# A change to a kernel

A Trainium2 kernel in raw Bass. Each change is traced through the code before it is run; then its result is given, and at the end why.

## The inputs

From the reference program:

~~~python
D_MODEL = 1024
BATCH = 1
SEQ = 256
DEPTH = 1
RET_HEADS = 8
RET_DK = 64
RET_DV = 128
RET_CHUNK = 128
ROPE_BASE = 10000.0
SB_HEADS = 8
SB_DH = 64
SB_BLOCK = 128
PEER_HEADS = 8
N_KEYS = 128
N_EXPERTS = N_KEYS * N_KEYS
PEER_TOPK = 16
PEER_DKEY = 256
PEER_CHUNK = 128
EPS = 1e-6
RET_QK = RET_HEADS * RET_DK
RET_V = RET_HEADS * RET_DV
SB_W = SB_HEADS * SB_DH
IN_SIZES = (RET_QK, RET_QK, RET_V, RET_V, SB_W, SB_W, SB_W, D_MODEL, D_MODEL)
IN_WIDTH = sum(IN_SIZES)
DEPTH_2 = 2
CHUNK = 64
N_MIXERS = 2
N_A_LAYERS = (DEPTH_2 + 1) // 2
N_B_LAYERS = DEPTH_2 // 2
SGU_CHUNK = 2 * CHUNK
SGU_HALF = D_MODEL
SGU_GROUPS = 16
SGU_GROUP_DIM = SGU_HALF // SGU_GROUPS
RWKV_HEAD_DIM = 64
RWKV_HEADS = D_MODEL // RWKV_HEAD_DIM
DECAY_LORA = 64
AAA_LORA = 64
GATE_LORA = 160
GN_EPS = 64e-5
N_SHIFT_MIX = 6
FFN_DIM = 2816
CONV_WIDTH = 3
RMS_EPS = 1e-6
_drawn_inputs = setup_inputs
def setup_inputs(seed=0):
    out = dict(first_inputs(seed))
    for name, value in second_inputs(seed + 1).items():
        if name != "x":
            out[name + "_2"] = value
    return out
def setup_inputs(seed=0):
    import zlib
    import numpy as np
    out = dict(_drawn_inputs(seed))
    spreads = {}
    factors = {'ret_k_norm': 2.995,
     'ret_group_norm': 2.78,
     'sb_q_norm': 3.978,
     'sb_k_norm': 4.257,
     'sgu_b_in_2': 3.666,
     'sgu_g_v_2': 5.213,
     'rwkv_w1_2': 8.0,
     'rwkv_w2_2': 8.0,
     'rwkv_a0_2': 3.331,
     'rwkv_a1_2': 8.0,
     'rwkv_a2_2': 8.0,
     'rwkv_k_k_2': 3.266,
     'rwkv_ln_w_2': 3.01,
     'rwkv_ln_b_2': 7.784,
     'ffn_conv_b_2': 3.216}
    for name, (base, spread) in spreads.items():
        noise = np.random.default_rng([zlib.crc32(name.encode()), seed]).standard_normal(out[name].shape)
        drawn = base * np.exp(spread * noise) if base else spread * noise
        out[name] = __import__('jax').numpy.asarray(drawn.astype(out[name].dtype))
    for name, factor in factors.items():
        out[name] = (out[name] * factor).astype(out[name].dtype)
    return out
~~~

## The kernel

This version passes the check below. Parts that the changes do not touch are left out, as marked.

~~~python
import numpy as np
import concourse.bass as bass
from concourse import mybir
P = 128
D = 1024
KT = D // P
SEQ = 256
TC = SEQ // P
HEADS = 8
DK = 64
DV = 128
N_KEYS = 128
TOPK = 16
SLOTS = HEADS * TOPK
# ... lines 15 to 19 left out
EPS = 1e-6
GN_EPS = 64e-5
MASKED = -30000.0
# ... lines 23 to 28 stand in the diff
AX = mybir.AxisListType.X
RQ, RK, RV, SQ, SK, SV, RG, GA, GB = 0, 512, 1024, 2048, 2560, 3072, 3584, 4608, 5632
PROJ_W = 6656
CONST_PARTS = [("ident", 128), ("decay", HEADS * 256), ("cos", 64), ("sin", 64), ("stick_neg", 128),
# ... lines 33 to 35 left out
CONST_AT = {}
_at = 0
for _n, _w in CONST_PARTS:
    CONST_AT[_n] = (_at, _w)
    _at += _w
CONST_W = _at
# ... lines 42 to 47 left out
for _n, _w in PARAM_PARTS:
    PARAM_AT[_n] = _at
    _at += _w
# ... lines 51 to 56 stand in the diff
L_BSB = L_BRET + N_BRET
L_WOUT = L_BSB + N_BSB
L_WQ = L_WOUT + N_WOUT
L_PEER_END = L_WQ + N_WQ
L_SIN = L_PEER_END
L_WS = L_SIN + 4
L_SOUT = L_WS + 1
L_SGU_END = L_SOUT + 2
# ... lines 65 to 73 left out
        self.uses = [0] * 8
        self.at = {}
        self.next = 0
    def take(self, name):
        b = self.next
        self.next = (b + 1) % 8
        self.at[name] = (b, self.uses[b])
# ... lines 81 to 88 left out
    def sync(self):
        self.eng.wait_ge(self.sem, self.n)
# ... lines 91 to 93 left out
def build(nc, d_x, d_const, d_param, d_rows, d_ring, d_k12, d_u, d_v, d_up, d_down, d_brow, d_final, d_out, upto=99):
    plan = BankPlan()
    sems = {}
    def S(name):
        if name not in sems:
            sems[name] = nc.alloc_semaphore(name)
        return sems[name]
    base = (nc.sbuf_base + 31) // 32 * 32
    total = (nc.sbuf_base + nc.sbuf_bytes_remaining - base) // 4
    def view(name, at, shape, dt=F32):
        return nc.alloc_sbuf_tensor_at(name, [P] + list(shape), dt, offset=base + 4 * at)
    at = 0
# ... lines 106 to 113 left out
    const = keep("const", [CONST_W])
    param = keep("param", [PARAM_W])
    k12 = keep("k12", [2, 128])
    X = keep("X", [TC, D])
    XN = keep("XN", [TC, D])
# ... lines 119 to 124 stand in the diff
    at += 1536
    RING_AT = at
    ring = view("ring", RING_AT, [RING, SLOT_W])
    ARENA_AT = RING_AT + RING * SLOT_W
    BROW_W = 3072
    BROW_AT = total - BROW_W
    ARENA_W = BROW_AT - ARENA_AT
    DECAY_AT = CONST_AT["decay"][0]
    def C(name):
        a, w = CONST_AT[name]
        return const[:, a:a + w]
# ... lines 136 to 140 left out
    cos, sin = (C(n).rearrange("p (c f) -> p c f", c=TC) for n in ("cos", "sin"))
# ... lines 142 to 151 left out
    assert a <= total, (a, BROW_AT, ARENA_W, RING_AT, total)
    SP = view("SP", XN_AT, [4, 384])
    retT = view("retT", XT_AT, [HEADS, SEQ])
    mixT = view("mixT", XN_AT, [KT, SEQ])
    Y = proj[:, :, RQ:RQ + 1024]
    scr = proj[:, :, SQ:SQ + 1024]
# ... lines 158 to 169 stand in the diff
    top_i = view("top_i", a, [TC, 16, TOPK], U32)
    a += 512
    top_if = view("top_if", a, [TC, 16, TOPK])
    a += 512
    best = view("best", a, [TC, HEADS, TOPK])
    a += 256
    pos = view("pos", a, [TC, SLOTS], U32)
    a += 256
    pos12 = view("pos12", a, [2, TC, SLOTS], U32)
    a += 512
    pos12f = view("pos12f", a, [2, TC, SLOTS])
# ... lines 181 to 197 stand in the diff
    b_s = view("b_s", BROW_AT + 2048, [8, P])
    uT = view("uT", ARENA_AT, [KT, SEQ])
    vv = view("vv", ARENA_AT + 2048, [TC, D])
    yT = view("yT", ARENA_AT + 4096, [KT, SEQ])
    sq_junk = view("sq_junk", ARENA_AT + 6144, [TC, D])
# ... lines 203 to 227 left out
        view(n, kslot[i], [PAIRS, P]) for i, n in enumerate(("m_xd", "m_yd", "m_ex", "m_x2", "m_y2", "m_x4", "m_y4", "m_r")))
    ak, rb, rk_, btok, ktok = (
        view(n, w, [PAIRS, P]) for n, w in (("ak", XT_AT), ("rb", XT_AT + 1024), ("rk_", XN_AT), ("btok", XN_AT + 1024),
                                            ("ktok", ARENA_AT + 2048 * 5 + 1024)))
# ... lines 232 to 239 left out
    PS = [nc.alloc_psum_tensor(f"bank{b}", [P, 512], F32) for b in range(8)]
    filled = [S(f"bank{b}_filled") for b in range(8)]
    drained = [S(f"bank{b}_drained") for b in range(8)]
    ring_loaded = [S(f"ring{i}_loaded") for i in range(RING)]
    release = {}
    def wait_filled(eng, name):
        b, k = plan.at[name]
        eng.wait_ge(filled[b], k + 1)
        return PS[b]
    def wait_drained(eng, name):
        b, k = plan.at[name]
        eng.wait_ge(drained[b], k + 1)
    def drain(name, ins):
        ins.then_inc(drained[plan.at[name][0]], 1)
    def wait_x(eng, i):
        if i == 0:
            for c in range(TC):
                eng.wait_ge(S(f"x{c}_loaded"), 16)
# ... lines 258 to 265 left out
        else:
            eng.wait_ge(S("experts_added" if i == 2 else "ffn_added"), 4)
    def bc(ap, shape):
        return ap.to_broadcast([P] + list(shape))
    with nc.Block() as block:
        @block.tensor
        def _(pe):
# ... lines 273 to 405 left out
            for c in range(TC):
                for g in range(4):
                    o = fill(("ps", c, g))
                    for j in range(4):
# ... lines 410 to 469 stand in the diff
            pe.wait_ge(S("experts_added"), 4)
            for j in range(2):
                cols("su", L_SIN + j, j, XT)
            for j in range(2):
                rows("sv", L_SIN + 2 + j, j, XT)
# ... lines 475 to 490 left out
            def feed_forward(l):
                transposes_of_norm(3 + 2 * l)
                for b in range(8):
                    pe.wait_ge(drained[b], plan.uses[b])
# ... lines 495 to 497 left out
                def up(n, s, loaded, reuse):
                    if reuse is not None:
                        pe.wait_ge(S("up_used"), reuse)
                    pe.wait_ge(S(f"up{s}_loaded"), loaded)
# ... lines 502 to 508 left out
                def down(n, s, loaded, last=False):
                    pe.wait_ge(S("hT_ready"), n + 1 + base_)
                    pe.wait_ge(S(f"down{s}_loaded"), loaded)
# ... lines 512 to 690 left out
        def _(sp):
            def load(n):
# ... lines 693 to 696 left out
                sp.dma_start(ring[:, n % RING, :], d_ring[n]).then_inc(ring_loaded[n % RING], 16)
            for c in range(TC):
                sp.dma_start(X[:, c, :], d_x[c * P:(c + 1) * P, :]).then_inc(S(f"x{c}_loaded"), 16)
            sp.dma_start(const[:, :], d_const).then_inc(S("const_loaded"), 16)
            sp.dma_start(param[:, :], d_param).then_inc(S("param_loaded"), 16)
            sp.dma_start(qk_gain[:, :, :], d_rows).then_inc(S("gain_loaded"), 16)
            sp.dma_start(k12[:, :, :], d_k12).then_inc(S("k12_loaded"), 16)
# ... lines 704 to 736 stand in the diff
                        load(n)
            def feed_loads(l):
                def pair(n, s, free):
                    if free is not None:
                        sp.wait_ge(S("up_filled"), free)
                    sp.dma_start(ring[:, s, :], d_up[l][n]).then_inc(S(f"up{s}_loaded"), 16)
                    if free is not None:
                        sp.wait_ge(S("hT_used"), free)
                    sp.dma_start(ring[:, 2 + s, 0:2048], d_down[l][n]).then_inc(S(f"down{s}_loaded"), 16)
# ... lines 746 to 755 left out
            if upto >= 7:
                sp.wait_ge(S("up_filled"), FBLOCKS)
                sp.wait_ge(S("hT_used"), FBLOCKS)
                for n in range(L_R, L_END):
                    if n < L_R + RING:
                        sp.dma_start(ring[:, n % RING, :], d_ring[n]).then_inc(ring_loaded[n % RING], 16)
# ... lines 762 to 779 left out
            else:
                wait_x(sp, {1: 0, 2: 1, 3: 1, 4: 2, 5: 3, 6: 4, 7: 5}[upto])
                for c in range(TC):
                    sp.wait_ge(S(f"x{c}_loaded"), 16)
# ... lines 784 to 786 left out
        def _(act):
            A = nc.scalar.activation
            step = Steps(act, S("act_steps"))
            def norm_sums(i):
                wait_x(act, i)
                for c in range(TC):
                    A(XN[:, c, :], X[:, c, :], ACT.Square, accum_out=stat[:, 2 * i + c:2 * i + c + 1]).then_inc(S("norm_ss"), 1)
                act.wait_ge(S("norm_ms"), i + 1)
                A(stat[:, 16 + 2 * i:18 + 2 * i], stat[:, 16 + 2 * i:18 + 2 * i], ACT.Sqrt).then_inc(S("norm_sd"), 1)
            def norm_turned(i, gain):
                for b in (1, 3):
                    o = wait_filled(act, ("xt", i, b))
                    for m in range(2):
                        t = A(XT[:, 2 * b + m, :], o[:, m * SEQ:(m + 1) * SEQ], ACT.Copy, scale=col(gain, 2 * b + m))
                    drain(("xt", i, b), t)
            def copy(name, dst):
                o = wait_filled(act, name)
                drain(name, A(dst, o[:, :], ACT.Copy))
# ... lines 805 to 807 left out
            if upto >= 2:
                for s in range(4):
                    act.wait_ge(S("qk_ms"), s + 1)
                    A(stat[:, 128 + 16 * s:144 + 16 * s], stat[:, 128 + 16 * s:144 + 16 * s], ACT.Sqrt).then_inc(S("qk_sd"), 1)
            for j in range(7, 13):
                for c in range(TC):
                    o = wait_filled(act, ("proj", j, c))
                    drain(("proj", j, c), A(proj[:, c, j * 512:(j + 1) * 512], o[:, :], ACT.Silu if j < 9 else ACT.Sigmoid))
# ... lines 816 to 820 left out
            for h in range(HEADS):
                o = wait_filled(act, ("ry", h))
                drain(("ry", h), A(Y[:, :, h * DV:(h + 1) * DV], o[:, 0:256].rearrange("p (c e) -> p c e", c=TC), ACT.Copy))
            act.wait_ge(S("ret_ms"), 1)
            A(stat[:, 416:432], stat[:, 416:432], ACT.Sqrt).then_inc(S("ret_sd"), 1)
            for half in range(2):
                act.wait_ge(S("minus_abs_ready"), half + 1)
                step(A(SP[:, :, :], SP[:, :, :], ACT.Exp))
                A(SP[:, :, :], SP[:, :, :], ACT.Ln, bias=C("ones")[:, 0:1]).then_inc(S("ln_ready"), 1)
# ... lines 830 to 832 left out
                A(W[:, :, :], Z[:, :, :], ACT.Exp).then_inc(S("stick_w_ready"), 1)
            for b in (1, 3):
                o = wait_filled(act, ("rt", b))
                for m in range(2):
                    t = A(retT[:, 2 * b + m, :], o[:, m * SEQ:(m + 1) * SEQ], ACT.Copy, scale=col("ret_group_norm", 2 * b + m))
                drain(("rt", b), t)
            for b in (1, 3):
                copy(("mt", b), mixT[:, 2 * b:2 * b + 2, :])
            if upto < 3:
# ... lines 842 to 876 stand in the diff
            norm_turned(2, "norm_mix0")
            for b in range(4):
                o = wait_filled(act, ("su", b))
                for m in range(2):
                    t = A(uT[:, 2 * b + m, :], o[:, m * SEQ:(m + 1) * SEQ], ACT.Gelu, bias=col("b_u", 2 * b + m))
                drain(("su", b), t)
# ... lines 883 to 887 left out
            for c in range(TC):
                A(sq_junk[:, c, :], vv[:, c, :], ACT.Square, accum_out=stat[:, 432 + c:433 + c]).then_inc(S("vv_ss"), 1)
            act.wait_ge(S("vv_ms"), 1)
            A(stat[:, 434:436], stat[:, 434:436], ACT.Sqrt).then_inc(S("vv_sd"), 1)
            if upto < 6:
                return
            def feed_forward(l):
# ... lines 895 to 898 left out
                def block_(n, s, first):
# ... lines 900 to 902 left out
                    for j in range(4):
                        z = PS[2 * s + j // 2][:, (j % 2) * SEQ:(j % 2 + 1) * SEQ]
                        tap = lambda k: param[:, bass.ds(n * 16 + (at_ + 4 * j + k), 1)]
                        A(acc[:, s, j, :], z, ACT.Identity, scale=tap(2), bias=tap(3)).then_inc(S("tap2_ready"), 1)
                    act.wait_ge(S("gate_conv"), n + (base_ + 1))
                    A(gate[:, s, :, :], acc[:, s, 0:2, :], ACT.Silu).then_inc(S("silu_ready"), 1)
# ... lines 909 to 926 left out
            drain(("lw",), A(lora[0:64, 0, :], o[0:64, 0:SEQ], ACT.Tanh))
            o = wait_filled(act, ("la",))
            drain(("la",), A(lora[0:64, 1, :], o[0:64, 0:SEQ], ACT.Copy))
            o = wait_filled(act, ("lg",))
            A(lora[:, 2, :], o[:, 0:SEQ], ACT.Sigmoid)
            drain(("lg",), A(lora[0:32, 3, :], o[0:32, SEQ:2 * SEQ], ACT.Sigmoid))
            for name, dst, bias in (("w2", sgT, "w0"), ("a2", aaT, "a0")):
                for b in range(4):
# ... lines 935 to 937 left out
                    drain((name, b), t)
# ... lines 939 to 942 left out
            A(ssT[:, :, :], ssT[:, :, :], ACT.Sqrt).then_inc(S("kk_sd"), 1)
            act.wait_ge(S("cl_ready"), 1)
            A(decT[:, :, :], clT[:, :, :], ACT.Exp).then_inc(S("exp_ready"), 1)
            A(incT[:, :, :], clT[:, :, :], ACT.Exp, scale=-1.0).then_inc(S("exp_ready"), 1)
            act.wait_ge(S("cl_before_ready"), 1)
            A(sgT[:, :, :], sgT[:, :, :], ACT.Exp).then_inc(S("exp_ready"), 1)
# ... lines 949 to 967 left out
        def _(ve):
            V = nc.vector
            step = Steps(ve, S("dve_steps"))
# ... lines 971 to 1036 left out
            for h in range(HEADS):
# ... lines 1038 to 1041 left out
                drain(("rs", h), V.tensor_tensor(PT[:, h % 2, SEQ:384], o[:, SEQ:384], decay[:, h, 0:P], ALU.mult))
# ... lines 1043 to 1053 left out
            V.tensor_scalar(stat[:, 416:432], stat[:, 400:416], 1.0 / DV, EPS, ALU.mult, ALU.add).then_inc(S("ret_ms"), 1)
# ... lines 1055 to 1061 left out
            for half in range(2):
                if half:
                    ve.wait_ge(S("stick_w_ready"), half)
                for h in range(4):
# ... lines 1066 to 1069 left out
                    drain(("zs", 4 * half + h), V.tensor_scalar(Z[:, h, P:2 * P], o[:, P:2 * P], DK ** -0.5, None, ALU.mult))
# ... lines 1071 to 1075 left out
                for h in range(4):
                    o = wait_filled(ve, ("cum", 4 * half + h))
                    drain(("cum", 4 * half + h), V.tensor_tensor(Z[:, h, :], Z[:, h, :], o[:, 0:384], ALU.subtract))
                wait_drained(ve, ("cum", 4 * half + 3))
                V.tensor_copy(stat[:, 480:481], C("ones")[:, 0:1]).then_inc(S("stick_log_ready"), 1)
                o = wait_filled(ve, ("sb", half))
                drain(("sb", half), V.tensor_copy(sbT[:, 2 * half:2 * half + 2, :], o[:, :].rearrange("p (m t) -> p m t", m=2)))
            for b in (0, 2):
# ... lines 1084 to 1086 left out
                drain(("rt", b), t)
# ... lines 1088 to 1090 left out
            for j in range(2):
                for c in range(TC):
                    o = wait_filled(ve, ("ya", j, c))
                    drain(("ya", j, c), V.tensor_tensor(Y[:, c, j * 512:(j + 1) * 512], o[:, :], proj[:, c, GA + j * 512:GA + (j + 1) * 512], ALU.mult))
            for j in range(2):
                for c in range(TC):
                    o = wait_filled(ve, ("yb", j, c))
                    t_ = tmp[:, c, j * 512:(j + 1) * 512]
                    drain(("yb", j, c), V.tensor_tensor(t_, o[:, :], proj[:, c, GB + j * 512:GB + (j + 1) * 512], ALU.mult))
# ... lines 1100 to 1103 left out
                copy(("mt", b), mixT[:, 2 * b:2 * b + 2, :].rearrange("p m t -> p (m t)"))
            add_to_x("wo")
            if upto < 3:
# ... lines 1107 to 1112 stand in the diff
                for m in range(n):
                    step.mark(V.max(val(m)[:, 0:8], src(m)))
                step.sync()
# ... lines 1116 to 1125 left out
                    step.mark(V.max_index(idx(m)[:, 8:16], val(m)[:, 8:16], src(m)))
                step.sync()
            for c in range(TC):
# ... lines 1129 to 1134 stand in the diff
                                     bc(v4[:, :, 1, :].unsqueeze(2), [HEADS, TOPK, TOPK]), ALU.add))
                flat = lambda h: cand[:, c, h, :, :].rearrange("p a b -> p (a b)")
                top16(HEADS, flat, lambda h: best[:, c, h, :], lambda h: pos[:, c, h * TOPK:(h + 1) * TOPK])
                step.mark(V.tensor_scalar(pos12[:, 0, c, :], pos[:, c, :], 4, None, ALU.logical_shift_right))
                step(V.tensor_scalar(pos12[:, 1, c, :], pos[:, c, :], TOPK - 1, None, ALU.bitwise_and))
                g4 = pick[:, 2, c, :].rearrange("p (h k) -> p h k", h=HEADS)
# ... lines 1141 to 1146 stand in the diff
                step.sync()
                for j in range(2):
                    o4 = oh[:, j, :, :].rearrange("p (h k) a -> p h k a", h=HEADS)
                    step.mark(V.tensor_tensor(o4, o4, bc(i4[:, :, j, :].unsqueeze(2), [HEADS, TOPK, TOPK]), ALU.mult))
# ... lines 1151 to 1195 stand in the diff
            norm_turned(2, "norm_mix0")
            ve.wait_ge(S("b_v_loaded"), 16)
            ve.wait_ge(S("b_s_loaded"), 16)
            for j in range(2):
                for c in range(TC):
                    o = wait_filled(ve, ("sv", j, c))
                    drain(("sv", j, c), V.tensor_tensor(vv[:, c, j * 512:(j + 1) * 512], o[:, :], b_v[:, j * 512:(j + 1) * 512], ALU.add))
            ve.wait_ge(ring_loaded[L_WS % RING], 16 * (L_WS // RING + 1))
            V.tensor_tensor(ws[:, :, :], ring[:, L_WS % RING, 0:2048].rearrange("p (g t) -> p g t", g=16), bc(C("up_to").unsqueeze(1), [16, P]), ALU.mult).then_inc(S("ws_ready"), 1)
            ve.wait_ge(S("vv_ss"), 2)
            V.tensor_scalar(stat[:, 434:436], stat[:, 432:434], 1.0 / D, EPS, ALU.mult, ALU.add).then_inc(S("vv_ms"), 1)
            ve.wait_ge(S("vv_sd"), 1)
            step(V.reciprocal(stat[:, 436:438], stat[:, 434:436]))
            for c in range(TC):
                V.tensor_scalar(vv[:, c, :], vv[:, c, :], stat[:, 436 + c:437 + c], None, ALU.mult).then_inc(S("vv_ready"), 1)
            for b in range(4):
                wait_drained(ve, ("su", b))
            for b in range(4):
# ... lines 1214 to 1218 left out
                drain(("sp", b), t)
# ... lines 1220 to 1260 left out
            for b in range(4):
                wait_drained(ve, ("xt", 4, b))
            step.mark(V.tensor_tensor(XX[:, :, 1:SEQ], XT[:, :, 0:SEQ - 1], XT[:, :, 1:SEQ], ALU.subtract))
            step(V.tensor_scalar(XX[:, :, 0:1], XT[:, :, 0:1], -1.0, None, ALU.mult))
            for n, (mu, after) in enumerate(((0, None), (2, None), (3, ("r", 3)), (1, ("k", 3)), (4, ("v", 1, 1)), (5, ("lw",)))):
                if after:
                    wait_filled(ve, after)
                for k in range(KT):
                    V.scalar_tensor_tensor(MX[n % 2][:, k, :], XX[:, k, :], col("mu", 8 * mu + k), XT[:, k, :], ALU.mult, ALU.add).then_inc(S("mix_ready"), 1)
# ... lines 1270 to 1314 left out
            for c in range(NRC):
# ... lines 1316 to 1336 left out
                def half_copy(b, name, dst):
                    o = wait_filled(ve, (name, c, b))
                    drain((name, c, b), V.tensor_copy(dst[:, 4 * b:4 * b + 4, :], quad(o)))
# ... lines 1340 to 1368 left out
                drain(("rhs", c), V.tensor_copy(rhs8[:, :, :], eight(o)))
                o = wait_filled(ve, ("u", c))
                drain(("u", c), V.tensor_copy(u8[:, :, :], eight(o)))
                wait_filled(ve, ("y_", c))
                o = wait_filled(ve, ("ds", c))
                drain(("ds", c), V.tensor_tensor(st8[:, :, :], eight(o), st8[:, :, :], ALU.add))
                wait_drained(ve, ("ds", c))
# ... lines 1376 to 1388 left out
            V.tensor_scalar(stat[:, 128:160], stat[:, 96:128], 1.0 / DK, GN_EPS, ALU.mult, ALU.add).then_inc(S("ys_ms"), 1)
# ... lines 1390 to 1401 left out
            for p in range(PAIRS):
# ... lines 1403 to 1408 left out
                drain(("yt", p), t)
# ... lines 1410 to 1415 left out
            ve.wait_ge(S("xn_ready"), 14)
            for c in range(TC):
# ... lines 1418 to 1423 stand in the diff
            nc.gpsimd.memset(starts[:, :], 1.0).then_inc(S("starts_ones"), 1)
            g.wait_ge(S("starts_ones"), 1)
# ... lines 1426 to 1431 left out
def _constants():
    out = np.zeros((P, CONST_W), np.float32)
    def put(name, a):
        at, w = CONST_AT[name]
# ... lines 1436 to 1460 left out
def _layout(inputs):
# ... lines 1462 to 1470 left out
    at = 0
# ... lines 1472 to 1482 left out
    ring = np.concatenate([
# ... lines 1484 to 1491 left out
    params += [column(f[f"rwkv_{n}_2"][0].reshape(-1)) for n in ("w0", "a0", "k_k", "k_a", "r_k")]
    for l in range(2):
        taps = np.concatenate([f["ffn_conv_w_2"][l], f["ffn_conv_b_2"][l][None]])
        params.append(taps.reshape(4, 2, FBLOCKS, 2, P).transpose(4, 2, 1, 3, 0).reshape(P, 176))
    params = np.concatenate(params, axis=1)
# ... lines 1497 to 1504 stand in the diff
    parity = lambda a: np.repeat(a, DK, axis=0)
    ln = [parity(f[f"rwkv_ln_{n}_2"][0].reshape(PAIRS, 2, DK).transpose(1, 0, 2).reshape(2, -1)) for n in "wb"]
    bs = parity(f["sgu_b_s_2"][0].reshape(8, 2, P).transpose(1, 0, 2).reshape(2, -1))
    brow = np.concatenate([wide(f["sgu_b_in_2"][0][D:]), ln[0], ln[1], bs], axis=1)
# ... lines 1509 to 1514 left out
def _program(nc, arrays, upto=99):
# ... lines 1516 to 1526 left out
~~~

## The check

Each version is built for the chip and then run in the instruction-level simulator with its race detector on. The run must end, and the outputs must be finite and agree with the reference within bounds. A version can fail by a data race, a semaphore race, a deadlock, NaN or inf, wrong values, a read of memory that it has not written, or a refusal by the build. The simulator fills memory that was never written with NaN and refuses most reads of bytes that still belong to an earlier tile. The race detector takes semaphore waits and drains, with what follows from them, as order. Queue order serves between TensorE's matmuls and transposes, except in the row-tile case below; on another engine it does not order a compute instruction's write after an earlier compute instruction's read, whatever the distance. It also counts as data races, when nothing orders them, two engines on one PSUM bank and 32-partition quadrant, reads included; two matmuls from different row tiles of one tiling mode into one bank and quadrant; and two Pool instructions in which different Q7 cores both read or both write the same 16 partitions, the cores being counted from each operand's start partition. A wait on an engine's compute instruction covers its earlier compute instructions. Most reads of SBUF or PSUM bytes last written under another tensor's name are refused, padding included.

## Change 1, to the kernel above

~~~diff
--- before.py
+++ after.py
@@ -23,6 +23,7 @@
 KNOCKED_OUT = -3.0e38
 DECAY_SCALE = -0.6065306597126334
 F32 = mybir.dt.float32
+F32R = mybir.dt.float32r
 U32 = mybir.dt.uint32
 ALU = mybir.AluOpType
 ACT = mybir.ActivationFunctionType
@@ -51,6 +52,7 @@
 PARAM_W = _at
 RING = 4
 SLOT_W = 4096
+ROWS_RING = 8
 N_WIN, N_BRET, N_BSB, N_WOUT, N_WQ = 13, 2, 1, 2, 4
 L_WIN = 0
 L_BRET = L_WIN + N_WIN
@@ -119,6 +121,7 @@
     XN_AT = at - TC * D
     XT = keep("XT", [KT, SEQ])
     XT_AT = at - KT * SEQ
+    QK_GAIN_AT = at
     qk_gain = keep("qk_gain", [4, DK])
     stat = keep("stat", [512])
     EXTRA_AT = at
@@ -158,12 +161,11 @@
     sbT = proj[:, 0, SQ:SQ + 1024].rearrange("p (m t) -> p m t", m=4)
     a = ARENA_AT
     qT = view("qT", a, [16, SEQ])
+    oh = view("oh", a, [2, SLOTS, TOPK])
     a += 4096
     sc = view("sc", a, [TC, 16, N_KEYS])
     a += 4096
     cand = view("cand", a, [TC, HEADS, TOPK, TOPK])
-    a += 4096
-    oh = view("oh", a, [2, SLOTS, TOPK])
     a += 4096
     top_v = view("top_v", a, [TC, 16, TOPK])
     a += 512
@@ -181,17 +183,27 @@
     a += 512
     pick = view("pick", a, [3, TC, SLOTS])
     a += 768
-    assert a <= BROW_AT, (a, BROW_AT, ARENA_W, RING_AT, total)
-    pickT = view("pickT", XN_AT, [3, SEQ])
-    gates = view("gates", RING_AT, [N_KEYS, SEQ])
+    HALF_TILES = N_KEYS // 2
+    EXP_ROUND, PICK_ROUND = 6, 7
+    table = view("table", RING_AT, [N_KEYS, SEQ])
     U_AT = RING_AT + N_KEYS * SEQ
-    u_ring = view("u_ring", U_AT, [2, 2, D])
-    onehot2 = view("onehot2", U_AT + 4096, [2, 4, N_KEYS])
-    onehot1 = view("onehot1", U_AT + 4096 + 1024, [2, 4, N_KEYS])
-    v_slots = [view("v_slot0", U_AT + 4096, [2, D])[:, :, :], const[:, DECAY_AT:DECAY_AT + 2048].rearrange("p (j n) -> p j n", j=2)]
-    assert U_AT + 4096 + 2048 <= total
-    act_h = view("act_h", EXTRA_AT, [2, SEQ])
-    aT = view("aT", EXTRA_AT + 512, [2, SEQ])
+    assert RING_AT + HALF_TILES * SEQ == ARENA_AT and a <= U_AT
+    rows_at = [U_AT + D * i for i in range(ROWS_RING - 1)] + [EXTRA_AT]
+    assert U_AT + D * (ROWS_RING - 1) <= total
+    rows_raw = [view(f"rows_raw{i}", w, [D]) for i, w in enumerate(rows_at)]
+    rows_lo = [view(f"rows_lo{i}", w, [D], F32R) for i, w in enumerate(rows_at)]
+    rows_hi = [view(f"rows_hi{i}", XT_AT + D * i, [D], F32R) for i in range(2)]
+    rows_hi_f = [t[:, :].bitcast(F32) for t in rows_hi]
+    x_hi = view("x_hi", XN_AT, [KT, SEQ], F32R)
+    x_hi_f = x_hi[:, :, :].bitcast(F32)
+    x_lo = view("x_lo", DECAY_AT, [KT, SEQ], F32R)
+    pickT = [view("keys1T", EXTRA_AT + D, [SEQ]), view("keys2T", EXTRA_AT + D + SEQ, [SEQ]), view("weightT", QK_GAIN_AT, [SEQ])]
+    keys2 = stat[:, 448:456].rearrange("p (s q) -> p s q", s=2)
+    onehot2 = view("onehot2", XN_AT, [2, 4, N_KEYS])
+    onehot1 = view("onehot1", XN_AT + 1024, [2, 4, N_KEYS])
+    a_hi = [view(f"a_hi{i}", XN_AT + SEQ * i, [SEQ], F32R) for i in range(2)]
+    a_hi_f = [t[:, :].bitcast(F32) for t in a_hi]
+    a_lo = [view(f"a_lo{i}", XN_AT + 512 + SEQ * i, [SEQ], F32R) for i in range(2)]
     b_v = view("b_v", BROW_AT, [D])
     ln_w = view("ln_w", BROW_AT + 1024, [PAIRS, DK])
     ln_b = view("ln_b", BROW_AT + 1536, [PAIRS, DK])
@@ -410,60 +422,77 @@
                         m = 4 * g + j
                         t = mm(o[:, j * P:(j + 1) * P], qT[:, m, c * P:(c + 1) * P], k12[:, m % 2, :], start=True, stop=True)
                     full(("ps", c, g), t)
+            for b in range(8):
+                used = plan.uses[b]
+                pe.wait_ge(drained[b], used)
+            pe.wait_ge(S("x_lo_ready"), 1)
+            def hidden(t, q, first):
+                o = PS[q % 4][:, 0:SEQ]
+                if not (first and q < 4):
+                    pe.wait_ge(S("hidden_used"), t - 3)
+                pe.wait_ge(S("u_hi_ready"), t + 1)
+                hi, lo = (w.rearrange("p (k e) -> p k e", k=KT) for w in (rows_hi[q % 2][:, :], rows_lo[q][:, :]))
+                for k in range(KT):
+                    mm(o, hi[:, k, :], x_hi[:, k, :], start=k == 0, stop=False)
+                    mm(o, hi[:, k, :], x_lo[:, k, :], start=False, stop=False)
+                pe.wait_ge(S("u_lo_ready"), t + 1)
+                for k in range(KT):
+                    m = mm(o, lo[:, k, :], x_hi[:, k, :], start=False, stop=k == KT - 1)
+                m.then_inc(S("hidden_filled"), 1)
+            def hidden_round(i, first=False):
+                for q in range(ROWS_RING):
+                    hidden(i * ROWS_RING + q, q, first)
+            hidden_round(0, True)
+            with pe.Fori(1, PICK_ROUND) as i:
+                hidden_round(i)
+            plan.next = 4
             for c in range(TC):
                 pe.wait_ge(S("pick_ready"), c + 1)
                 o = fill(("pk", c))
                 for j in range(3):
                     t = nc.tensor.transpose(o[:, j * P:(j + 1) * P], pick[:, j, c, :], ident)
                 full(("pk", c), t)
-            for b in range(8):
-                used = plan.uses[b]
-                pe.wait_ge(drained[b], used)
+            with pe.Fori(PICK_ROUND, N_KEYS // ROWS_RING) as i:
+                hidden_round(i)
             def gate_group(s, ready):
-                pe.wait_ge(S("onehot_ready"), ready)
+                pe.wait_ge(S("onehot1_ready"), ready)
+                pe.wait_ge(S("onehot2_ready"), ready)
                 for q in range(4):
                     t = mm(PS[s][:, q * P:(q + 1) * P], onehot2[:, s, q, :], onehot1[:, s, q, :], start=True, stop=True)
                 t.then_inc(S("gates_filled"), 1)
+            pe.wait_ge(S("hidden_used"), N_KEYS)
             gate_group(0, 1)
             gate_group(1, 2)
             with pe.Fori(1, SEQ // 8) as i:
                 for s in range(2):
-                    pe.wait_ge(S("gates_copied"), i * 2 + s - 1)
+                    pe.wait_ge(S("gates_applied"), i * 2 + s - 1)
                     gate_group(s, i * 2 + s + 1)
-            pe.wait_ge(S("gates_copied"), SEQ // 4)
+            for c in range(TC):
+                wait_drained(pe, ("pk", c))
             if upto < 4:
                 return
-            for b in range(4):
-                mm(PS[4 + b][:, :], C("zeros"), const[:, CONST_AT["cos"][0]:CONST_AT["cos"][0] + 512], start=True, stop=False, skip_group_check=True)
-            def hidden(t, q, loaded):
-                if loaded is not None:
-                    pe.wait_ge(S(f"u{q // 2}_loaded"), loaded)
-                u = u_ring[:, q // 2, q % 2, :].rearrange("p (k e) -> p k e", k=KT)
-                for k in range(KT):
-                    m = mm(PS[q % 2][:, 0:SEQ], u[:, k, :], XT[:, k, :], start=k == 0, stop=k == KT - 1)
-                m.then_inc(S("hidden_filled"), 1)
-            def output(t, q, loaded, last=False):
-                pe.wait_ge(S("aT_ready"), t + 1)
-                if loaded is not None:
-                    pe.wait_ge(S(f"v{q // 2}_loaded"), loaded)
-                for c in range(TC):
-                    for h in range(2):
-                        m = mm(PS[4 + 2 * c + h][:, :], aT[:, q % 2, c * P:(c + 1) * P], v_slots[q // 2][:, q % 2, h * 512:(h + 1) * 512],
-                               start=False, stop=last, skip_group_check=True)
-                m.then_inc(S("aT_used"), 1)
-            def four(i, first):
-                for q in range(4):
-                    if not (first and q < 2):
-                        pe.wait_ge(S("hidden_used"), i * 4 + q - 1)
-                    hidden(i * 4 + q, q, i * 16 + 16 if q % 2 == 0 else None)
-                    if q:
-                        output(i * 4 + q - 1, q - 1, i * 16 + 16 if (q - 1) % 2 == 0 else None)
-                    elif not first:
-                        output(i * 4 - 1, 3, None)
-            four(0, True)
-            with pe.Fori(1, N_KEYS // 4) as i:
-                four(i, False)
-            output(N_KEYS - 1, 3, None, last=True)
+            def output(t, q, first=False, last=False):
+                banks = [(c, h, PS[4 + 2 * c + h][:, :]) for c in range(TC) for h in range(2)]
+                rows_of = lambda w, h: w[:, h * 512:(h + 1) * 512]
+                tokens = lambda w, c: w[:, c * P:(c + 1) * P]
+                pe.wait_ge(S("v_hi_ready"), t + 1)
+                pe.wait_ge(S("a_hi_ready"), t + 1)
+                for c, h, o in banks:
+                    mm(o, tokens(a_hi[q % 2], c), rows_of(rows_hi[q % 2], h), start=first, stop=False, skip_group_check=True)
+                pe.wait_ge(S("a_lo_ready"), t + 1)
+                for c, h, o in banks:
+                    mm(o, tokens(a_lo[q % 2], c), rows_of(rows_hi[q % 2], h), start=False, stop=False, skip_group_check=True)
+                pe.wait_ge(S("v_lo_ready"), t + 1)
+                for c, h, o in banks:
+                    m = mm(o, tokens(a_hi[q % 2], c), rows_of(rows_lo[q], h), start=False, stop=last, skip_group_check=True)
+                m.then_inc(S("rows_used"), 1)
+            for q in range(ROWS_RING):
+                output(q, q, first=q == 0)
+            with pe.Fori(1, N_KEYS // ROWS_RING - 1) as i:
+                for q in range(ROWS_RING):
+                    output(i * ROWS_RING + q, q)
+            for q in range(ROWS_RING):
+                output(N_KEYS - ROWS_RING + q, q, last=q == ROWS_RING - 1)
             if upto < 5:
                 return
             transposes_of_norm(2)
@@ -704,33 +733,40 @@
             last = {1: L_BRET, 2: L_WQ, 3: L_PEER_END, 4: L_PEER_END}.get(upto, L_PEER_END)
             for n in range(last):
                 load(n)
+            if upto >= 3:
+                for j in range(N_WOUT):
+                    for c in range(TC):
+                        wait_filled(sp, ("wo", j, c))
+                for q in range(ROWS_RING):
+                    sp.dma_start(rows_raw[q][:, :], d_u[q]).then_inc(S(f"u{q}_loaded"), 16)
+                with sp.Fori(1, N_KEYS // ROWS_RING) as i:
+                    for q in range(ROWS_RING):
+                        sp.wait_ge(S("hidden_filled"), i * ROWS_RING + (q + 1 - ROWS_RING))
+                        sp.dma_start(rows_raw[q][:, :], d_u[i * ROWS_RING + q]).then_inc(S(f"u{q}_loaded"), 16)
             if upto >= 4:
-                for c in range(TC):
-                    wait_drained(sp, ("pk", c))
-                def expert(m, s, free):
-                    if free is not None:
-                        sp.wait_ge(S("hidden_filled"), free)
-                    sp.dma_start(u_ring[:, s, :, :], d_u[m]).then_inc(S(f"u{s}_loaded"), 16)
-                    if free is not None:
-                        sp.wait_ge(S("aT_used"), free)
-                    sp.dma_start(v_slots[s], d_v[m]).then_inc(S(f"v{s}_loaded"), 16)
-                sp.wait_ge(S("gates_filled"), SEQ // 4)
-                expert(0, 0, None)
-                expert(1, 1, None)
-                with sp.Fori(1, N_KEYS // 4) as i:
-                    expert(i * 2, 0, i * 4 - 2)
-                    expert(i * 2 + 1, 1, i * 4)
+                for q in range(ROWS_RING):
+                    sp.wait_ge(S("hidden_filled"), N_KEYS - ROWS_RING + q + 1)
+                    sp.dma_start(rows_raw[q][:, :], d_v[q]).then_inc(S(f"v{q}_loaded"), 16)
+                def v_rounds(start, stop):
+                    with sp.Fori(start, stop) as i:
+                        for q in range(ROWS_RING):
+                            sp.wait_ge(S("rows_used"), i * ROWS_RING + (q + 1 - ROWS_RING))
+                            sp.dma_start(rows_raw[q][:, :], d_v[i * ROWS_RING + q]).then_inc(S(f"v{q}_loaded"), 16)
+                v_rounds(1, HALF_TILES // ROWS_RING + 2)
             if upto >= 5:
-                sp.wait_ge(S("aT_ready"), N_KEYS)
-                sp.wait_ge(S("aT_used"), N_KEYS)
+                sp.wait_ge(S("rows_used"), HALF_TILES)
+                for n in range(L_SIN, L_SIN + RING):
+                    sp.dma_start(ring[:, n % RING, :], d_ring[n]).then_inc(ring_loaded[n % RING], 16)
+            if upto >= 4:
+                v_rounds(HALF_TILES // ROWS_RING + 2, N_KEYS // ROWS_RING)
+            if upto >= 5:
+                sp.wait_ge(S("rows_used"), N_KEYS)
                 sp.dma_start(b_v[:, :], d_brow[:, 0:1024]).then_inc(S("b_v_loaded"), 16)
                 sp.dma_start(b_s[:, :, :], d_brow[:, 2048:3072].rearrange("p (m t) -> p m t", m=8)).then_inc(S("b_s_loaded"), 16)
                 sp.dma_start(ln_w[:, :, :], d_brow[:, 1024:1536].rearrange("p (m v) -> p m v", m=8)).then_inc(S("ln_loaded"), 16)
                 sp.dma_start(ln_b[:, :, :], d_brow[:, 1536:2048].rearrange("p (m v) -> p m v", m=8)).then_inc(S("ln_loaded"), 16)
-                for n in range(L_SIN, L_SGU_END):
-                    if n < L_SIN + RING:
-                        sp.dma_start(ring[:, n % RING, :], d_ring[n]).then_inc(ring_loaded[n % RING], 16)
-                    elif release.get(n - RING) is None:
+                for n in range(L_SIN + RING, L_SGU_END):
+                    if release.get(n - RING) is None:
                         sp.wait_ge(S("ws_ready"), 1)
                         sp.dma_start(ring[:, n % RING, :], d_ring[n]).then_inc(ring_loaded[n % RING], 16)
                     else:
@@ -842,35 +878,68 @@
                 return
             norm_sums(1)
             norm_turned(1, "norm_ffn")
+            for b in range(4):
+                wait_drained(act, ("xt", 1, b))
+            A(x_hi[:, :, :], XT[:, :, :], ACT.Copy).then_inc(S("x_hi_ready"), 1)
             for b in range(1, 8, 2):
                 copy(("pq", b), qT[:, 2 * b:2 * b + 2, :])
             for c in range(TC):
                 for g in range(4):
                     copy(("ps", c, g), sc[:, c, 4 * g:4 * g + 4, :])
+            act.wait_ge(S("x_lo_ready"), 1)
+            def hidden_gelu(t, q):
+                act.wait_ge(S("hidden_filled"), t + 1)
+                A(table[:, t, :], PS[q % 4][:, 0:SEQ], ACT.Gelu_apprx_tanh).then_inc(S("hidden_used"), 1)
+            def hidden_round(i, first=False):
+                for q in range(ROWS_RING):
+                    t = i * ROWS_RING + q
+                    early = first and q < 2
+                    if not early:
+                        act.wait_ge(S("hidden_filled"), t - 1)
+                    act.wait_ge(S(f"u{q}_loaded"), i * 16 + 16)
+                    A(rows_hi[q % 2][:, :], rows_raw[q][:, :], ACT.Copy).then_inc(S("u_hi_ready"), 1)
+                    if not early:
+                        hidden_gelu(t - 2, (q - 2) % ROWS_RING)
+            hidden_round(0, True)
+            with act.Fori(1, EXP_ROUND) as i:
+                hidden_round(i)
             for c in range(TC):
                 act.wait_ge(S("margin_ready"), c + 1)
                 A(pick[:, 2, c, :], pick[:, 2, c, :], ACT.Exp).then_inc(S("margin_exp"), 1)
+            with act.Fori(EXP_ROUND, HALF_TILES // ROWS_RING) as i:
+                hidden_round(i)
             for c in range(TC):
                 o = wait_filled(act, ("pk", c))
-                drain(("pk", c), A(pickT[:, :, c * P:(c + 1) * P], o[:, 0:384].rearrange("p (j t) -> p j t", j=3), ACT.Copy))
-            def gate_copy(n, s, first):
-                act.wait_ge(S("gates_filled"), n + 1)
-                A(gates[:, :, bass.ds(n * 4, 4)], PS[s][:, :].rearrange("p (q n) -> p n q", q=4), ACT.Copy).then_inc(S("gates_copied"), 1)
-            with act.Fori(0, SEQ // 8) as i:
+                for j in range(3):
+                    t = A(pickT[j][:, c * P:(c + 1) * P], o[:, j * P:(j + 1) * P], ACT.Copy)
+                drain(("pk", c), t)
+            with act.Fori(HALF_TILES // ROWS_RING, N_KEYS // ROWS_RING) as i:
+                hidden_round(i)
+            for t in (N_KEYS - 2, N_KEYS - 1):
+                hidden_gelu(t, t % ROWS_RING)
+            def keys_of_group(n, s):
+                A(keys2[:, s, :], pickT[1][:, bass.ds(n * 4, 4)], ACT.Copy).then_inc(S("keys2_ready"), 1)
+            for s in range(2):
+                keys_of_group(s, s)
+            with act.Fori(1, SEQ // 8) as i:
                 for s in range(2):
-                    gate_copy(i * 2 + s, s, False)
+                    act.wait_ge(S("onehot2_ready"), i * 2 + (s - 1))
+                    keys_of_group(i * 2 + s, s)
             if upto < 4:
                 return
-            def expert_gelu(t, s, first):
-                act.wait_ge(S("hidden_filled"), t + 1)
-                if not first:
-                    act.wait_ge(S("aT_ready"), t - 1)
-                A(act_h[:, s, :], PS[s][:, 0:SEQ], ACT.Gelu_apprx_tanh).then_inc(S("hidden_used"), 1)
-            expert_gelu(0, 0, True)
-            expert_gelu(1, 1, True)
-            with act.Fori(1, N_KEYS // 2) as i:
-                for s in range(2):
-                    expert_gelu(i * 2 + s, s, False)
+            def output_round(i, first=False):
+                for q in range(ROWS_RING):
+                    t = i * ROWS_RING + q
+                    act.wait_ge(S(f"v{q}_loaded"), i * 16 + 16)
+                    if not (first and q < 2):
+                        act.wait_ge(S("rows_used"), t - 1)
+                    A(rows_hi[q % 2][:, :], rows_raw[q][:, :], ACT.Copy).then_inc(S("v_hi_ready"), 1)
+                    if first and q == 0:
+                        act.wait_ge(S("gates_applied"), SEQ // 4)
+                    A(a_hi[q % 2][:, :], table[:, t, :], ACT.Copy).then_inc(S("a_hi_ready"), 1)
+            output_round(0, True)
+            with act.Fori(1, N_KEYS // ROWS_RING) as i:
+                output_round(i)
             if upto < 5:
                 return
             norm_sums(2)
@@ -1107,6 +1176,8 @@
                 return
             norm_rows(1)
             norm_turned(1, "norm_ffn")
+            ve.wait_ge(S("x_hi_ready"), 1)
+            V.tensor_tensor(x_lo[:, :, :], XT[:, :, :], x_hi_f, ALU.subtract).then_inc(S("x_lo_ready"), 1)
             for b in range(0, 8, 2):
                 copy(("pq", b), qT[:, 2 * b:2 * b + 2, :].rearrange("p m t -> p (m t)"))
             def top16(n, src, val, idx):
@@ -1129,6 +1200,8 @@
                 for g in range(4):
                     wait_drained(ve, ("ps", c, g))
                 top16(16, lambda m: sc[:, c, m, :], lambda m: top_v[:, c, m, :], lambda m: top_i[:, c, m, :])
+                if c:
+                    step.sync()
                 step.mark(V.tensor_copy(top_if[:, c, :, :], top_i[:, c, :, :]))
                 v4 = top_v[:, c, :, :].rearrange("p (h j) k -> p h j k", j=2)
                 step(V.tensor_tensor(cand[:, c, :, :, :], bc(v4[:, :, 0, :].unsqueeze(3), [HEADS, TOPK, TOPK]),
@@ -1141,6 +1214,7 @@
                 V.tensor_tensor(g4, best[:, c, :, :], bc(best[:, c, :, 0:1], [HEADS, TOPK]), ALU.subtract).then_inc(S("margin_ready"), 1)
                 step(V.tensor_copy(pos12f[:, :, c, :], pos12[:, :, c, :]))
                 i4 = top_if[:, c, :, :].rearrange("p (h j) k -> p h j k", j=2)
+                wait_filled(ve, ("ps", TC - 1, 3))
                 for j in range(2):
                     step.mark(V.tensor_tensor(oh[:, j, :, :], bc(pos12f[:, j, c, :].unsqueeze(2), [SLOTS, TOPK]),
                                               bc(C("iota")[:, 0:TOPK].unsqueeze(1), [SLOTS, TOPK]), ALU.is_equal))
@@ -1151,45 +1225,47 @@
                 step.sync()
                 for j in range(2):
                     step.mark(V.tensor_reduce(pick[:, j, c, :], oh[:, j, :, :], AX, ALU.add))
+                step.sync()
+            for c in range(TC):
+                g4 = pick[:, 2, c, :].rearrange("p (h k) -> p h k", h=HEADS)
                 ve.wait_ge(S("margin_exp"), c + 1)
                 step(V.tensor_reduce(stat[:, 448:456], g4, AX, ALU.add))
                 step(V.reciprocal(stat[:, 464:472], stat[:, 448:456]))
                 V.tensor_tensor(g4, g4, bc(stat[:, 464:472].unsqueeze(2), [HEADS, TOPK]), ALU.mult).then_inc(S("pick_ready"), 1)
             for c in range(TC):
                 wait_drained(ve, ("pk", c))
-            def one_hots(n, s, first):
-                if not first:
-                    ve.wait_ge(S("gates_filled"), n - 1)
+            ve.wait_ge(S("hidden_filled"), N_KEYS)
+            def weighted_rows(n, s):
                 for q in range(4):
-                    of = lambda j: pickT[:, j, bass.ds(n * 4 + q, 1)]
-                    V.tensor_scalar(onehot2[:, s, q, :], C("iota"), of(1), None, ALU.is_equal)
+                    of = lambda j: pickT[j][:, bass.ds(n * 4 + q, 1)]
                     t = V.tensor_scalar(onehot1[:, s, q, :], C("iota"), of(0), of(2), ALU.is_equal, ALU.mult)
-                t.then_inc(S("onehot_ready"), 1)
-            one_hots(0, 0, True)
-            one_hots(1, 1, True)
-            with ve.Fori(1, SEQ // 8) as i:
+                t.then_inc(S("onehot1_ready"), 1)
+            def apply_gates(n, s):
+                ve.wait_ge(S("gates_filled"), n + 1)
+                h = table[:, :, bass.ds(n * 4, 4)]
+                V.tensor_tensor(h, PS[s][:, :].rearrange("p (q n) -> p n q", q=4), h, ALU.mult).then_inc(S("gates_applied"), 1)
+            for s in range(2):
+                weighted_rows(s, s)
+            ve.wait_ge(S("hidden_used"), N_KEYS)
+            with ve.Fori(0, SEQ // 8 - 1) as i:
                 for s in range(2):
-                    one_hots(i * 2 + s, s, False)
+                    apply_gates(i * 2 + s, s)
+                    weighted_rows(i * 2 + (s + 2), s)
+            for s in range(2):
+                apply_gates(SEQ // 4 - 2 + s, s)
             if upto < 4:
                 return
-            def gated(t, s, first):
-                ve.wait_ge(S("hidden_used"), t + 1)
-                if not first:
-                    ve.wait_ge(S("aT_used"), t - 1)
-                V.tensor_tensor(aT[:, s, :], act_h[:, s, :], gates[:, t, :], ALU.mult).then_inc(S("aT_ready"), 1)
-            ve.wait_ge(S("gates_copied"), SEQ // 4)
-            gated(0, 0, True)
-            gated(1, 1, True)
-            with ve.Fori(1, N_KEYS // 2) as i:
-                for s in range(2):
-                    gated(i * 2 + s, s, False)
+            with ve.Fori(0, N_KEYS // ROWS_RING) as i:
+                for q in range(ROWS_RING):
+                    ve.wait_ge(S("v_hi_ready"), i * ROWS_RING + (q + 1))
+                    V.tensor_tensor(rows_lo[q][:, :], rows_raw[q][:, :], rows_hi_f[q % 2], ALU.subtract).then_inc(S("v_lo_ready"), 1)
             def add_open_banks(sem, ready, count):
                 ve.wait_ge(S(ready), count)
                 for c in range(TC):
                     for h in range(2):
                         x = X[:, c, h * 512:(h + 1) * 512]
                         V.tensor_tensor(x, PS[4 + 2 * c + h][:, :], x, ALU.add).then_inc(S(sem), 1)
-            add_open_banks("experts_added", "aT_used", N_KEYS)
+            add_open_banks("experts_added", "rows_used", N_KEYS)
             if upto < 5:
                 return
             norm_rows(2)
@@ -1418,6 +1494,33 @@
                 V.tensor_tensor(XN[:, c, :], XN[:, c, :], g_final[:, :], ALU.mult).then_inc(S("out_ready"), 1)
         @block.gpsimd
         def _(g):
+            if upto < 3:
+                return
+            with g.Fori(0, N_KEYS // ROWS_RING) as i:
+                for q in range(ROWS_RING):
+                    g.wait_ge(S("u_hi_ready"), i * ROWS_RING + (q + 1))
+                    nc.gpsimd.tensor_tensor(rows_lo[q][:, :], rows_raw[q][:, :], rows_hi_f[q % 2], ALU.subtract).then_inc(S("u_lo_ready"), 1)
+            for c in range(TC):
+                wait_drained(g, ("pk", c))
+            g.wait_ge(S("hidden_filled"), N_KEYS)
+            def rows_of_keys2(n, s):
+                g.wait_ge(S("keys2_ready"), n + 1)
+                for q in range(4):
+                    t = nc.gpsimd.tensor_scalar(onehot2[:, s, q, :], C("iota"), keys2[:, s, q:q + 1], None, ALU.is_equal)
+                t.then_inc(S("onehot2_ready"), 1)
+            for s in range(2):
+                rows_of_keys2(s, s)
+            with g.Fori(1, SEQ // 8) as i:
+                for s in range(2):
+                    g.wait_ge(S("gates_filled"), i * 2 + (s - 1))
+                    rows_of_keys2(i * 2 + s, s)
+            if upto < 4:
+                return
+            with g.Fori(0, N_KEYS // ROWS_RING) as i:
+                for q in range(ROWS_RING):
+                    t = i * ROWS_RING + q
+                    g.wait_ge(S("a_hi_ready"), i * ROWS_RING + (q + 1))
+                    nc.gpsimd.tensor_tensor(a_lo[q % 2][:, :], table[:, t, :], a_hi_f[q % 2], ALU.subtract).then_inc(S("a_lo_ready"), 1)
             if upto < 7:
                 return
             g.wait_ge(S("vst_loaded"), 16 * 8)
@@ -1497,8 +1600,8 @@
     assert params.shape == (P, PARAM_W)
     rows = np.stack([f[n][0] for n in ("ret_q_norm", "ret_k_norm", "sb_q_norm", "sb_k_norm")])
     k12 = np.stack([f["peer_sub_keys_1"][0].T, f["peer_sub_keys_2"][0].T], axis=1)
-    u = f["peer_u"][0].reshape(N_KEYS // 2, 2, N_KEYS, KT, P).transpose(0, 4, 1, 3, 2).reshape(N_KEYS // 2, P, 2, D)
-    v = f["peer_v"][0].reshape(N_KEYS // 2, 2, N_KEYS, D).transpose(0, 2, 1, 3)
+    u = f["peer_u"][0].reshape(N_KEYS, N_KEYS, KT, P).transpose(0, 3, 2, 1).reshape(N_KEYS, P, D)
+    v = f["peer_v"][0].reshape(N_KEYS, N_KEYS, D)
     up = f["ffn_w_up_2"].reshape(2, KT, P, 2, FBLOCKS, 256).transpose(0, 4, 2, 3, 1, 5).reshape(2, FBLOCKS, P, SLOT_W)
     down = f["ffn_w_down_2"].reshape(2, FBLOCKS, 2, P, D).transpose(0, 1, 3, 2, 4).reshape(2, FBLOCKS, P, 2 * D)
     wide = lambda a: np.broadcast_to(a.reshape(1, -1), (P, a.size))
~~~

### Trace

1. Hunks in order.
- Names: `F32R`, `ROWS_RING = 8`, `QK_GAIN_AT`.
- Arena: `oh` moves onto `qT`. `gates`, `u_ring`, `v_slots`, `act_h`, `aT` go. `table`, `rows_raw/lo/hi`, `x_hi`, `x_lo`, `pickT` (three views), `keys2`, `a_hi`, `a_lo` come.
- PE: `hidden` on banks 0-3 for all 128 tiles, `pk` on banks 4-5 in the middle, gate groups on banks 0-1, `output` on banks 4-7.
- SP: `u{q}_loaded`, `v{q}_loaded`, early ring loads.
- ACT: hi copies, Gelu into `table`, `keys2`, `a_hi`.
- DVE: `x_lo`, split pick loop, `onehot1`, `apply_gates`, v low parts.
- Pool: u low parts, `onehot2`, `a_lo`.
- Host: u and v become one tile per row.

2. Space.
- `RING_AT + HALF_TILES*SEQ` = RING_AT+16384 = ARENA_AT.
- Arena: 3*4096 + 512+512+512+256+256+512+512+768 = 16128 <= 16384, so `a <= U_AT` holds.
- Extra: 1024+256+256 = 1536, exactly the reserve. `weightT` takes 256 words, as `qk_gain` did.
- Top: U_AT+7168 = ARENA_AT+23552. The old assert guaranteed only ARENA_AT+20224+3072 = 23296, so 256 words (1 KiB) are not proved. `CONST_PARTS` and `PARAM_PARTS` are partly left out, so the total cannot be formed. This stays open.

3. `x_hi` lies over XN and `x_lo` over decay. ACT waits for all four `("xt",1,b)` drains before `x_hi`, so PE has read XN and both engines have written XT. DVE waits `x_hi_ready` before `x_lo`, and that wait follows its own drains, later than its decay reads. PE waits `x_lo_ready`. The width 2048 equals decay's `HEADS * 256`. Closed.

4. `rows_hi` lies over XT. Could ACT overwrite XT while somebody reads it? ACT first copies `("ps", c, g)` up to the last, whose fill comes after every `pq` matmul on PE. `x_lo_ready` covers the DVE read and ACT's own read. Closed.

5. u pipeline, tile 0: SP loads raw0 after `wo` is filled. ACT waits `u0_loaded` 16, writes hi0 and increments `u_hi_ready` to 1. Pool subtracts in place into `rows_lo[0]`; ACT's read of raw0 has finished. PE runs hi x hi and hi x lo, waits `u_lo_ready` 1, then runs lo x hi.
- Tile 2 reuses hi0: ACT waits `hidden_filled` 1, and PE had waited for Pool's reader of hi0.
- Tile 8: SP waits `hidden_filled` 1 and reloads raw0; ACT waits `u0_loaded` 32. One transfer per semaphore is in flight.
- PE tile 4 waits `hidden_used` 1, the Gelu of tile 0, on bank 0. Tile 64 waits 61, the Gelu of tile 60, bank 0 again.
- End: tiles 126 and 127 use q 6 and 7, banks 2 and 3, matching `q % 4`.
The raw and lo names share bytes, but each is read only after a write under its own name.

6. Do early u loads hit live data? The `wo` fill follows the `mt` drains, hence the Y and tmp work. The layout of some attention buffers is left out; the printed order puts their consumers earlier.

7. `table` over ring and arena. Tiles 0-63 cover ring slots, and the wq matmuls are done. ACT round 8 writes from tile 62, and both `pk` fills are awaited before it; PE transposed `pick` only after `pick_ready`, which follows all of DVE's arena work. Round 7 ends with tile 61, inside the ring. Closed.

8. Does the mixed order deadlock? ACT waits `margin_ready` before round 6; DVE's margin work needs only the `ps` copies. PE reaches `pk` after tile 55. ACT has served that by round 6, and its round 7 needs `hidden_filled` at most 62, tiles 0-61. PE passes `pk` with `pick_ready`, which needs `margin_exp`, already given. ACT then waits for the `pk` fill. No cycle.

9. `oh` over `qT`: 2*128*16 = 4096 words. DVE waits for `("ps", TC-1, 3)` before the first write, so PE's reads are over. The c=1 writes follow the closing `step.sync()` of c=0. In the new loop, `stat[:, 464:472]` at c=1 is written after `step(tensor_reduce)`, whose wait covers the earlier gate multiply. `stat[:, 448:456]` is rewritten after the stepped reciprocal.

10. `pickT` and `keys2`. ACT reads `pickT[1]`, which it wrote itself. Between stand `u_hi_ready` of round 8, PE's wait on it, and ACT's wait on `hidden_filled`, which orders them. `keys2` lies in stat 448..455; DVE's last use precedes `pick_ready`, then `pk`, then ACT.

11. Gate groups. n=0,1: `onehot1` and `onehot2` overwrite `x_hi` only after `hidden_filled` 128 on both writers, and PE waits `hidden_used` 128 before banks 0-1.
- n=2: ACT waits `onehot2_ready` 1, Pool waits `gates_filled` 1, and DVE rewrites `onehot1` slot 0 after `apply_gates(0)`. PE waits `gates_applied` 1.
- Last: the DVE loop i=30 makes rows 62 and 63; the tail applies 62 and 63. Total 64.
The product has key 2 on partitions and key 1 on columns, matching `table[:, t, :]` and the new host reshapes. The DVE operand pair has one PSUM input, which is legal. Pool touches SBUF only.

12. Output. ACT's first hi copies have no `rows_used` wait, but ACT already awaited `hidden_filled` 128 through the last Gelu. `a_hi` overwrites `onehot2` after `gates_applied` 64. Tile 2 waits `rows_used` 1; PE's completion covers Pool's read of `a_hi` and DVE's read of `rows_hi`. Pool's `a_lo` slot is protected by the same wait through `a_hi_ready`. Banks 4-7 start with `start=first` at tile 0 only, after the `pk` drains; `stop` comes at tile 127.

13. SP reload: v round i slot q waits for the tile eight earlier. The ring load waits `rows_used` 64, and every reader of table tiles 0-63 precedes that. `b_v` and its companions wait `rows_used` 128. Ring counts keep their order, with the old conditional split into two loops.

14. `plan.next = 4` leaves 6 after `pk`. The following `xt` fills land on 6,7,0,1, with banks 6-7 read by `add_open_banks` outside the plan. The norm feeding them waits `experts_added` 4, so it is closed. XN reuse by ACT waits for the same count.

15. F32R: all six matmul operands are written as F32R by ACT, DVE or Pool, and both operands match in dtype. The omitted lo x lo term is small. The Trainium skill does not say how Pool rounds this dtype. Top-k scores stay in plain F32 through `qT`, so selection does not change.

16. Weighing: no printed wait leaves a buffer open. The open points are the 1 KiB at the top of SBUF, semaphore and register totals, and builder treatment of F32R, all build matters. The riskiest new access is ACT writing `table` over the arena while picks are pending; `wait_filled(act, ("pk", c))` before round 8 closes it. The forecast is a pass, with a build refusal as the chief alternative.

Verdict before the run: it passes the check (chance of passing: 80 in 100).

### Result

The version passed the check.

## Why change 1 passed

A near version failed with a data race:

~~~text
RaceCondition: Single-core race (core 0)
WRITE(oh_68) without proper synchronization with prior op READ(qT_67) which is PE instruction #625, but this WRITE is only synchronized with PE instructions through #624.
Prior Instruction I-971 :  PE Matmult wait:S[bank4_drained]>=13 out=[dt.float32@bank4_set:[[512, 128], [1, 128]]] in=[dt.float32@k12_51_set:[[256, 128], [1, 128]], dt.float32@qT_67_set+128:[[4096, 128], [1, 128]]] start_tensor_calc=True stop_tensor_calc=True tile_size=(128, 128) tile_position=(0, 0) 
[cut]
~~~

From that version to this one:

~~~diff
--- before.py
+++ after.py
@@ -1215,4 +1215,5 @@
                 step(V.tensor_copy(pos12f[:, :, c, :], pos12[:, :, c, :]))
                 i4 = top_if[:, c, :, :].rearrange("p (h j) k -> p h j k", j=2)
+                wait_filled(ve, ("ps", TC - 1, 3))
                 for j in range(2):
                     step.mark(V.tensor_tensor(oh[:, j, :, :], bc(pos12f[:, j, c, :].unsqueeze(2), [SLOTS, TOPK]),
~~~

The change puts `oh` at the base of `qT` (`oh = view("oh", a, [2, SLOTS, TOPK])`, before `a += 4096`). Both hold 4096 words. The first `is_equal` write for chunk 0 covers 2048 of them, which are the `qT` columns of both chunks for m = 0 to 7, and the second covers the rest. PE still needs the second half: the `ps` matmuls read `qT[:, m, c * P:(c + 1) * P]` for c = 1. At c = 0, the vector engine has waited only for the drains of `("ps", 0, g)`, which prove PE's chunk 0 groups and nothing later.

`wait_filled(ve, ("ps", TC - 1, 3))` supplies the order. It waits for the last score group, and by the check's text a wait on an engine's compute instruction covers its earlier compute instructions.

The near version lacks only that line. Its message names WRITE(oh_68) against READ(qT_67), PE instruction #625, with synchronization only through #624. The operand `qT_67_set+128` is m = 0, c = 1, so the read is the first matmul of `("ps", 1, 0)`, just past what the chunk 0 drains prove. The deciding rule, that such a write needs a wait reaching the read, comes from the check and the message.

The other reuses shown are closed by other waits, among them those on the `xt` drains, `x_hi_ready`, `("pk", c)`, `hidden_filled`, `hidden_used`, `gates_filled`, `gates_applied` and `rows_used`.

The trace in hindsight. The forecast was right. Step 9 decided it: 2*128*16 = 4096 words, the whole of `qT`, and the wait on `("ps", TC-1, 3)` before the first `oh` write. It did not say that the chunk 0 drains alone fall short, which the near version's message shows.



Step 2 left 256 words at the top of SBUF unproved, because widths are left out; the build settles that they fit. Step 6 rested on left-out attention layout for the early u loads, and the run reports no race there. Step 16's doubts about semaphore and register totals and the builder's handling of F32R are settled for build and simulator. Step 15's question about Pool rounding is settled only as far as the simulated values agree; the chip was not run.

To carry over. When a scratch buffer is moved onto an operand that TensorE reads in chunks, compare the whole extent of the first write with all chunks still to be read. Require a wait that reaches the last of those matmuls, not only the drains of the current chunk.
